# A change to a kernel

A Trainium2 kernel in raw Bass. Each change is traced through the code before it is run; then its result is given, and at the end why.

## The inputs

From the reference program:

~~~python
D_MODEL = 1024
BATCH = 1
SEQ = 512
DEPTH = 1
HEAD_DIM = 64
N_BRANCHES = 4
BRANCH_WIDTH = D_MODEL // 4
A_HEADS = BRANCH_WIDTH // HEAD_DIM
A_PATTERNS = ((128, 1), (512, 4), (2048, 16))
A_BLOCK = 128
B_HEADS = BRANCH_WIDTH // HEAD_DIM
B_LATENT = D_MODEL // 16
IDX_HEADS = 8
IDX_DIM = 32
TOPK_MAX = 256
TOPK_DIV = 4
Q_BLOCK = 128
C_HEADS = 4
C_KEY_DIM = 32
C_VAL_DIM = BRANCH_WIDTH // C_HEADS
C_GATE_RANK = 16
C_GATE_TAU = 16.0
C_CHUNK = 64
D_HEADS = 4
D_HEAD_SIZE = BRANCH_WIDTH // D_HEADS
D_DECAY_RANK = 16
D_ICLR_RANK = 16
D_GATE_RANK = 32
D_GN_EPS = 64e-5
D_IN_WIDTH = 3 * BRANCH_WIDTH + D_DECAY_RANK + D_ICLR_RANK + D_GATE_RANK
RPB_BUCKETS = 32
RPB_MAX_DIST = 2048
RPB_HEADS = A_HEADS + B_HEADS
MOE_GROUPS = 4
MOE_PER_GROUP = 8
MOE_EXPERTS = MOE_GROUPS * MOE_PER_GROUP
MOE_TOPK = 2
MOE_HIDDEN = 256
DN_ALPHA = (2 * DEPTH) ** 0.25
DN_BETA = (8 * DEPTH) ** -0.25
LN_EPS = 1e-5
IN_WIDTH = sum(w for _, w in IN_SPLITS)
DEPTH_2 = 2
GRID_W = 64
def setup_inputs(seed=0):
    out = dict(first_inputs(seed))
    for name, value in second_inputs(seed + 1).items():
        if name != "x":
            out[name + "_2"] = value
    return out
def setup_inputs(seed=0):
    import zlib
    import numpy as np
    out = dict(_drawn_inputs(seed))
    spreads = {}
    factors = {'b_kv_gain': 3.473,
     'c_norm_gain': 3.212,
     'd_w2': 3.517,
     'd_a0': 3.596,
     'd_k_k': 8.0,
     'd_k_a': 3.297,
     'd_gn_w': 4.162,
     'd_gn_b': 8.0,
     'router_g_bias': 6.278,
     'router_e_bias': 6.493,
     'norm_mem_g_2': 8.0,
     'ret_norm_g_2': 6.73,
     'pool_scale_2': 4.256,
     'na_q_norm_g_2': 8.0,
     'na_k_norm_g_2': 8.0,
     'na_rpb_2': 56.615,
     'mem_q_norm_g_2': 8.0,
     'mem_k_norm_g_2': 8.0,
     'norm_ffn_g_2': 2.965}
    for name, (base, spread) in spreads.items():
        noise = np.random.default_rng([zlib.crc32(name.encode()), seed]).standard_normal(out[name].shape)
        drawn = base * np.exp(spread * noise) if base else spread * noise
        out[name] = __import__('jax').numpy.asarray(drawn.astype(out[name].dtype))
    for name, factor in factors.items():
        out[name] = (out[name] * factor).astype(out[name].dtype)
    return out
~~~

## The kernel

This version passes the check below. Parts that the changes do not touch are left out, as marked.

~~~python
import math
from contextlib import ExitStack, contextmanager
import numpy as np
import concourse.bass as bass
from concourse import mybir
F32 = mybir.dt.float32
F32R = mybir.dt.float32r
ALU = mybir.AluOpType
ACT = mybir.ActivationFunctionType
AX = mybir.AxisListType
SEQ, D, FF, LAYERS, EXPERTS = 512, 1024, 2816, 2, 32
KT = D // 128
# ... lines 13 to 22 left out
MOE_CHUNKS = 3
# ... lines 24 to 26 left out
OVERFLOW = 2 * (-(-(2 * SEQ // (ROWS + 1)) // 2))
BASE_PASSES, OVER_PASSES = EXPERTS // 2, OVERFLOW // 2
PASSES = BASE_PASSES + OVER_PASSES
PASS_KINDS = ["base", "base"] + (OVER_PASSES - 1) * ["base", "over", "base"] + ["over"]
PASS_ORDER = [(kind, PASS_KINDS[:n].count(kind)) for n, kind in enumerate(PASS_KINDS)]
PASS_CHUNKS = 6
# ... lines 33 to 59 left out
class Order:
    def __init__(self, engine, sem):
        self.engine, self.sem, self.n = engine, sem, 0
    def __call__(self, instruction):
        instruction.then_inc(self.sem, 1)
        self.n += 1
        self.engine.wait_ge(self.sem, self.n)
class Stream:
    def __init__(self, nc, ctx, dram):
        self.dram = dram
        self.raw = ctx.enter_context(nc.sbuf_tensor("w_raw", [128, SLOTS, CHUNK], F32))
        self.hi = self.lo = None
        self.zero = ctx.enter_context(nc.sbuf_tensor("w_zero", [128, 1], F32))
        self.loaded = [ctx.enter_context(nc.semaphore(f"w_loaded{s}")) for s in range(SLOTS)]
        self.rounded = ctx.enter_context(nc.semaphore("w_rounded"))
        self.split = ctx.enter_context(nc.semaphore("w_split"))
        self.used = ctx.enter_context(nc.semaphore("w_used"))
# ... lines 77 to 116 left out
    def subtract(self, engine, upto=None):
        upto = self.to_split if upto is None else upto
        for c in range(self.n_split, upto):
            s = c % SLOTS
            engine.wait_ge(self.rounded, self.turn + (c + 1))
            engine.tensor_tensor(self.lo[:, s, :], self.raw[:, s, :], self.hi[:, s, :].bitcast(F32),
                                 ALU.subtract).then_inc(self.split, 1)
        self.n_split = upto
    def take(self, pe, n=1):
        c, b = divmod(self.blocks, 16)
        assert b + n <= 16
# ... lines 128 to 157 left out
class EarlyGates:
    def __init__(self, k, nc, ctx, first_chunk, tiles, banks, out):
        self.k, self.first, self.tiles, self.banks, self.out = k, first_chunk, tiles, banks, out
        self.loaded = [ctx.enter_context(nc.semaphore(f"gate_w_loaded{s}")) for s in range(2)]
        self.x_in = ctx.enter_context(nc.semaphore("gate_x_in"))
        self.made = ctx.enter_context(nc.semaphore("gate_made"))
        self.copied = ctx.enter_context(nc.semaphore("gate_copied"))
        self.stored = [ctx.enter_context(nc.semaphore(f"gate_stored{s}")) for s in range(2)]
# ... lines 166 to 203 left out
    def end(self, sp):
        assert self.n_stored == self.tiles
        for s in self.stored:
            sp.wait_ge(s, 8 * self.tiles)
    def check(self):
        assert self.n_copied == self.tiles and self.blocks == KT * self.tiles
@contextmanager
def stage(k, *names, drained=False):
    nc = k.nc
    with ExitStack() as ctx:
        sems = [ctx.enter_context(nc.semaphore(n)) for n in names]
# ... lines 215 to 221 left out
def memory(k, **shapes):
    with ExitStack() as ctx:
        out = []
        for name, shape in shapes.items():
# ... lines 226 to 229 left out
            out.append(ctx.enter_context(k.nc.sbuf_tensor(f"{name}_{k.tensors}", [128, *shape], dt)))
# ... lines 231 to 435 left out
def merge(k, scale_residual, x_dram, early, early_dram, tail):
    ws = k.ws
    late = [u for u in range(4 * KT) if u not in early]
    with memory(k, yh=("r", KT, SEQ), yl=("r", KT, SEQ), mh=("r", KT, SEQ), ml=("r", KT, SEQ), sig=(2, SEQ),
# ... lines 440 to 443 left out
        assert ws.blocks % 16 == 0 and (KT * len(late) + 8 * KT) % 16 == 0
# ... lines 445 to 636 left out
def attention(k, units, outs, probt, strip_loads=(), gates=None, kept=None):
    steps = len(units) // 2
    assert all(a["rows"] == slice(0, 64) and b["rows"] == slice(64, 128) and a["cols"] == b["cols"] and a["n"] == b["n"]
# ... lines 640 to 642 left out
    assert all(u["bias"] is not None or u["scale"] == 1.0 for u in units)
# ... lines 644 to 1273 left out
    before = lambda c, n: SETS * (c // 2) + n
# ... lines 1275 to 1463 left out
                            step(last)
                elif n == 7:
                    last = dve.tensor_copy(ln["s2"][:, :, :], four(bank[2][:, :]))
                elif n <= 11:
                    last = dve.tensor_tensor(ln["x"], ln["x"], four(bank[0][:, :]), ALU.add)
                elif n == 12:
                    last = dve.tensor_copy(ln["rr"].rearrange("p (h v) -> p h v", h=4)[:, 0:4:2, :],
                                           bank[1][:, 0:128].rearrange("p (h v) -> p h v", h=2))
                elif n == 13:
                    last = dve.tensor_copy(ln["uu"], bank[3][:, 0:256])
                else:
                    b = bank[2][:, 0:128].rearrange("p (a t) -> p a t", a=2)
                    if c:
                        step(dve.tensor_tensor(z[:, :, :], z[:, :, :], b, ALU.add))
                    else:
                        step(dve.tensor_copy(z[:, :, :], b))
                    step(dve.tensor_scalar(z[:, 0, :], z[:, 0, :], zs[:, 0, c:c + 1], None, ALU.mult))
                    last = dve.tensor_scalar(z[:, 1, :], z[:, 1, :], zs[:, 1, c:c + 1], None, ALU.mult)
                last.then_inc(taken[c % 2], 1)
def moe(k, gain1, bias1, gain2, bias2):
    ws = k.ws
    c0 = FIRST_CHUNKS - EARLY_CHUNKS
    expert0 = FIRST_CHUNKS
    assert ws.n_loaded == c0 and ws.n_split == c0 and ws.blocks == 16 * c0
    ws.skipped, ws.limit = EARLY_CHUNKS + EXPERTS * MOE_CHUNKS, None
    ws.plan(0)
    ws.to_load = c0 + SLOTS
    ident, ones, up, numbers = const(k, "ident"), const(k, "ones"), const(k, "up"), const(k, "count")
    route_bias = k.mats1[:, 512:548]
    four = lambda name: const(k, name).rearrange("p (q e) -> p q e", q=4)
    norm_names = norm_programs(k, k.res, gain1, bias1, k.eps[:, 0:1], True, (None,) * 5, out=k.res)[0]
    with memory(k, ring=(RING - RELOADED - 4, CHUNK), work=(13 * SEQ,), xt=(3, KT * 128), xtm=(4, D),
                router=(KT, 36), lg=(4, 36), pick=(4, 4), m=(4, 8), le=(4, 32), wide=(4, 32), hot=(2, 4, 32),
                gates=(2, 4), mask=(4, 32), rank=(4, 32), per=(4, 32), cmp=(OVERFLOW, 32), at=(8, 8),
                slot=(2, PASSES), weight_row=(MOE_CHUNKS, OVERFLOW), stats=(4, 12), moments=(4, 4), ids=("i", 2, PASSES),
                weight_ids=("i", MOE_CHUNKS, OVERFLOW)) as (
            ring, work, xt, xtm, router, lg, pick, m, le, wide, hot, gates, mask, rank, per, cmp, at, slot,
            weight_row, stats, moments, ids, weight_ids), \
            stage(k, "router_in", "logits_ready", "exp_ready", "best_ready", "rows_turned", "rows_out", "rows_stored",
                  "mask_ready", "ranks_ready", "places_ready", "slots_ready", "weights_placed", "ids_ready", "vector_order",
                  *(f"chunk_in{n}" for n in range(RING)), "g_used", "x_cleared",
                  "x_turned", "x_low", "x_high", "silu_ready", "mixed", "turned",
                  "turned_copied", "y_ready", "y_low", "y_high", "picked_in0", "picked_in1", "picked_in2", "picked_in3", "summed_y",
                  "rstd_done", "normed", "back_turned", "res_ready", "res_ready2", "tail_square_used", "tail_log_ready", "squared_rows", "params_in", *norm_names, drained=True) as (
                block, router_in, logits_ready, exp_ready, best_ready, rows_turned, rows_out, rows_stored,
                mask_ready, ranks_ready, places_ready, slots_ready, weights_placed, ids_ready, order,
                chunk_in0, chunk_in1, chunk_in2, chunk_in3, chunk_in4, chunk_in5, chunk_in6, chunk_in7, chunk_in8,
                chunk_in9, chunk_in10, chunk_in11, chunk_in12, chunk_in13, chunk_in14, chunk_in15, chunk_in16, g_used, x_cleared,
                x_turned, x_low, x_high, silu_ready, mixed, turned,
                turned_copied, y_ready, y_low, y_high, picked_in0, picked_in1, picked_in2, picked_in3, summed_y,
                rstd_done, normed, back_turned, res_ready, res_ready2, square_used, log_ready, squared_rows, params_in, *norm_sems):
        nrm = work[:, :].rearrange("p (a n) -> p a n", n=SEQ)
        norm = norm_programs(k, k.res, gain1, bias1, k.eps[:, 0:1], True,
                             (nrm[:, 0:2, :], nrm[:, 0:3, :], nrm[:, 3, :], nrm[:, 4, :], nrm[:, 5:13, :]),
                             out=k.res)[1]
        half_of_res = lambda a: k.res[:, 4 * a:4 * a + 4, :].rearrange("p a n -> p (a n)")
        slots = [ws.raw[:, 0, :], ws.raw[:, 1, :], *(k.before_halves[:, n, :] for n in range(RELOADED)),
                 *(ring[:, n, :] for n in range(RING - RELOADED - 4)), half_of_res(0), half_of_res(1)]
        assert len(slots) == RING
        chunk_in = [chunk_in0, chunk_in1, chunk_in2, chunk_in3, chunk_in4, chunk_in5, chunk_in6, chunk_in7, chunk_in8,
                    chunk_in9, chunk_in10, chunk_in11, chunk_in12, chunk_in13, chunk_in14, chunk_in15, chunk_in16]
        over_in = k.over_in
        number = lambda b, part, side: PASS_CHUNKS * b + 2 * part + side
        buffer_of = lambda b, part, side: number(b, part, side) % RING
        gathered, scattered = k.gathered, k.scattered
        picked_in = [picked_in0, picked_in1, picked_in2, picked_in3]
        x_rows = [work[:, D * s:D * s + D] for s in range(3)]
        y_rows = [work[:, D * s:D * s + D] for s in (3, 4)]
        small = [work[:, 5 * D + 256 * s:5 * D + 256 * s + 256] for s in range(6)]
        silu, mid, hid = small[0:2], small[2:4], small[4:6]
        first_y = [ring[:, 2, 0:D], ring[:, 2, D:2 * D], x_rows[0], x_rows[1]]
        second_y = [ring[:, 0, 0:D], ring[:, 0, D:2 * D], ring[:, 1, 0:D], ring[:, 1, D:2 * D]]
        row_hot = [work[:, 3 * D + 128 * n:3 * D + 128 * n + 128] for n in range(8)]
        block_hot = [work[:, 4 * D + PASSES * n:4 * D + PASSES * n + PASSES] for n in range(8)]
        squares = [work[:, D * n:D * n + D].rearrange("p (t n) -> p t n", n=128) for n in (2, 3)]
        halves = [slice(0, SEQ), slice(SEQ, 2 * SEQ)]
        tile = lambda t: slice(128 * t, 128 * t + 128)
        side_rows = [slice(ROWS * s, ROWS * s + ROWS) for s in range(2)]
        columns_of = lambda t, side: slice(128 * t + ROWS * side, 128 * t + ROWS * side + ROWS)
        column = [n if kind == "base" else BASE_PASSES + n for kind, n in PASS_ORDER]
# ... lines 1544 to 1550 stand in the diff
                engine.wait_ge(chunk_in[own % RING], 16 * loads)
        def wait_used(engine, c):
            b, part = c // PASS_CHUNKS, c % PASS_CHUNKS // 2
            if part < 2:
                engine.wait_ge(g_used, 2 * b + part + 1)
            else:
                engine.wait_ge(y_ready, 2 * b + 2)
        def wait_released(engine, b, part, side):
            if number(b, part, side) >= RING:
                wait_used(engine, number(b, part, side) - RING)
        @block.sync
        def _(sp):
            def load(b, part):
                for side in range(2):
                    wait_released(sp, b, part, side)
                    e = PASS_ORDER[b][1] + BASE_PASSES * side
                    n = buffer_of(b, part, side)
                    sp.dma_start(slots[n], ws.dram[expert0 + MOE_CHUNKS * e + part, :, :]).then_inc(chunk_in[n], 16)
            sp.dma_start(router[:, :, :], k.dram["router"]).then_inc(router_in, 16)
            base = [(b, part) for b in range(PASSES) if PASS_ORDER[b][0] == "base" for part in range(MOE_CHUNKS)]
            early = [p for p in base if number(*p, 1) < RING - 2]
            assert base[:len(early)] == early
            for b, part in early:
                load(b, part)
            for q in range(4):
                sp.wait_ge(rows_out, 2 * q + 2)
                sp.dma_start(k.rows_dram[128 * q:128 * q + 128, :], xtm[:, q, :]).then_inc(rows_stored, 16)
            sp.wait_ge(rows_turned, 8)
            for b, part in base[len(early):]:
                load(b, part)
            for slot_of_raw in range(SLOTS):
                wait_used(sp, max(range(slot_of_raw, PASSES * PASS_CHUNKS, RING)))
            ws.load(sp)
            for s in range(2):
                sp.wait_ge(scattered[s], 16 * ((PASSES + 1 - s) // 2))
            for q in range(4):
                for p, y in ((0, first_y), (1, second_y)):
                    r = SEQ * p + 128 * q
                    sp.dma_start(y[q], k.picked_dram[r:r + 128, :]).then_inc(picked_in[q], 16)
            ws.to_load = c0 + SLOTS + 1
            ws.load(sp)
            sp.dma_start(k.par2[:, :], k.dram["params2"][0, :, :]).then_inc(params_in, 16)
            sp.wait_ge(params_in, 16)
        @block.gpsimd
        def _(pool):
            weight_rows = ws.dram.rearrange("c p n -> (c p) n")
            def gather(b):
                if b < 3:
                    if b == 0:
                        pool.wait_ge(x_cleared, 1)
                        pool.wait_ge(ids_ready, 1)
                        pool.wait_ge(rows_stored, 64)
                else:
                    pool.wait_ge(x_turned, 2 * b - 4)
                pool.indirect_dma_start(x_rows[b % 3], None, k.rows_dram,
                                        bass.IndirectOffsetOnAxis(ids[:, 0, column[b]:column[b] + 1], 0),
                                        bounds_check=SEQ - 1, oob_is_err=False).then_inc(gathered[b % 3], 16)
            def load_over(b):
# ... lines 1609 to 1633 stand in the diff
        @block.tensor
        def _(pe):
            norm["tensor_start"](pe, *norm_sems)
            pe.wait_ge(router_in, 16)
            for t in range(KT):
                norm["tensor"](pe, t, *norm_sems)
                for q in range(4):
                    last = pe.matmul(k.bank[4 + q][:, 0:36], k.res[:, t, tile(q)], router[:, t, :], start=t == 0,
                                     stop=t == KT - 1)
            last.then_inc(logits_ready, 1)
            for n in range(8):
                if n >= 2:
                    pe.wait_ge(rows_out, n - 1)
                for t in range(4):
                    last = pe.transpose(k.bank[2 + n % 2][:, tile(t)], k.res[:, 4 * (n % 2) + t, tile(n // 2)], ident)
                last.then_inc(rows_turned, 1)
            pe.wait_ge(mask_ready, 1)
            for q in range(4):
                for r in range(q):
                    pe.matmul(k.bank[0][:, 32 * q:32 * q + 32], ones, mask[:, r, :], start=r == 0, stop=False)
                pe.matmul(k.bank[0][:, 32 * q:32 * q + 32], up, mask[:, q, :], start=q == 0, stop=True)
            for q in range(4):
                last = pe.matmul(k.bank[1][:, 0:32], ones, mask[:, q, :], start=q == 0, stop=q == 3)
            last.then_inc(ranks_ready, 1)
            pe.wait_ge(places_ready, 2)
            for n in range(8):
                last = pe.matmul(k.bank[4][:, 0:PASSES], row_hot[n], block_hot[n], start=n == 0, stop=n == 7)
            last.then_inc(slots_ready, 1)
            def gate_up(b):
                out = k.bank[b % 2]
                for part in range(2):
                    for side in range(2):
                        wait_chunk(pe, b, part, side)
                    pe.wait_ge((x_low, x_high)[part], b + 1)
                    for t in range(4 * part, 4 * part + 4):
                        for side in range(2):
                            g = slots[buffer_of(b, part, side)]
                            last = pe.matmul(out[side_rows[side], :], xt[:, b % 3, columns_of(t, side)],
                                             g[:, SEQ * (t % 4):SEQ * (t % 4) + SEQ], start=t == 0, stop=t == KT - 1)
                    last.then_inc(g_used, 1)
            def turn_rows(b):
                pe.wait_ge(gathered[b % 3], 16 * (b // 3 + 1))
                if b:
                    pe.wait_ge(x_low, b)
                    pe.wait_ge(x_high, b)
                for half in range(2):
                    for t in range(4):
                        last = pe.transpose(k.bank[2 + half][:, tile(t)], x_rows[b % 3][:, tile(4 * half + t)], ident)
                    last.then_inc(x_turned, 1)
            def down(b):
                pe.wait_ge(turned_copied, b + 1)
                for side in range(2):
                    wait_chunk(pe, b, 2, side)
                if b:
                    pe.wait_ge(y_low, b)
                    pe.wait_ge(y_high, b)
                for half in range(2):
                    for u in range(2):
                        for side in range(2):
                            d = slots[buffer_of(b, 2, side)]
                            last = pe.matmul(k.bank[4 + half][side_rows[side], :], hid[b % 2][:, columns_of(u, side)],
                                             d[:, D * u + SEQ * half:D * u + SEQ * half + SEQ], start=u == 0,
                                             stop=u == 1)
                    last.then_inc(y_ready, 1)
            def turn_hidden(b):
                pe.wait_ge(mixed, b + 1)
                for u in range(2):
                    last = pe.transpose(k.bank[6][:, tile(u)], mid[b % 2][:, tile(u)], ident)
                last.then_inc(turned, 1)
            turn_rows(0)
            turn_rows(1)
            for b in range(PASSES):
                gate_up(b)
                if b:
                    down(b - 1)
                if b + 2 < PASSES:
                    turn_rows(b + 2)
                turn_hidden(b)
            down(PASSES - 1)
            def sum_squares(q):
# ... lines 1714 to 1719 left out
            for q in range(4):
                pe.wait_ge(normed, q + 1)
                if q == 0:
                    pe.wait_ge(y_low, PASSES)
                    pe.wait_ge(y_high, PASSES)
# ... lines 1725 to 1732 left out
        def _(act):
# ... lines 1734 to 1757 left out
            for b in range(PASSES):
# ... lines 1759 to 1762 left out
                if b + 2 < PASSES:
                    rows_low(b + 2)
            y_out_low(PASSES - 1)
# ... lines 1766 to 1797 left out
        def _(dve):
# ... lines 1799 to 1838 left out
            count, over, upto, base = (per[:, j, :] for j in range(4))
            rk, ob, ex, turn, row, blk, side, spans = (at[:, j, :] for j in range(8))
# ... lines 1841 to 1849 left out
            step(dve.tensor_reduce(over, held_by, AX.X, ALU.add))
            step(dve.tensor_tensor_scan(upto, ones[:, 0:32], over, 0.0, ALU.mult, ALU.add))
            step(dve.scalar_tensor_tensor(base, upto, EXPERTS - 1.0, over, ALU.add, ALU.subtract))
# ... lines 1853 to 1859 left out
            for of, out in ((base, ob), (numbers[:, 0:32], ex)):
# ... lines 1861 to 1873 left out
            step(dve.tensor_scalar(side, blk, float(BASE_PASSES), None, ALU.is_ge))
            step(dve.tensor_scalar(spans, blk, float(EXPERTS), None, ALU.is_ge))
            step(dve.tensor_tensor(row, row, spans, ALU.subtract))
            step(dve.tensor_scalar(spans, blk, float(EXPERTS + OVER_PASSES), None, ALU.is_ge))
            step(dve.tensor_tensor(row, row, side, ALU.add))
            step(dve.scalar_tensor_tensor(blk, side, -float(BASE_PASSES), blk, ALU.mult, ALU.add))
            step(dve.tensor_tensor(row, row, spans, ALU.add))
            step(dve.scalar_tensor_tensor(blk, spans, -float(OVER_PASSES), blk, ALU.mult, ALU.add))
# ... lines 1882 to 1886 left out
            held = work[:, 4 * D:4 * D + 8 * PASSES].rearrange("p (b e) -> p b e", e=PASSES)
            step(dve.tensor_tensor(held, first(PASSES), spread8(blk, PASSES), ALU.is_equal))
            dve.tensor_tensor(held, held, spread8(const(k, "ids"), PASSES), ALU.mult).then_inc(places_ready, 1)
            dve.wait_ge(slots_ready, 1)
            step(dve.tensor_scalar(slot[:, 0, :], k.bank[4][:, 0:PASSES], float(NOWHERE), None, ALU.add))
# ... lines 1892 to 1917 left out
            for b in range(PASSES):
# ... lines 1919 to 1922 left out
                if b + 2 < PASSES:
# ... lines 1924 to 1926 left out
            y_out_high(PASSES - 1)
# ... lines 1928 to 1944 left out
def prepare(k, i, par, eps, pj, rv, nv, mk, mv, work, lgam, bias_dram):
# ... lines 1946 to 1948 left out
    assert ws.blocks == 16 * chunk0 and ws.to_split == chunk0 + 12
# ... lines 1950 to 1963 left out
    with memory(k, made=(2, 512), tab=(60,), rcol=(4,), region=(4 * n_pad,), memh=("r", KT, 256),
# ... lines 1965 to 1968 left out
        half_names, halves = halve_programs(k, lambda t: par("mix", t), lambda engine, t: None)
        with stage(k, "mats_in", "mem_in", "tables_in", "strips_in", "share_in", "tab_in", "sel_in0", "sel_in1",
# ... lines 1971 to 1984 left out
            def select_rows(engine, c):
                engine.dma_start(made[64:96, c % 2, :], k.dram["na_rows"][:, 512 * c:512 * c + 512]).then_inc(
# ... lines 1987 to 2360 left out
def merge_and_feed_forward(k, gain, next_gain, eps, next_params, out):
# ... lines 2362 to 2365 left out
    with memory(k, ha=("r", nf, SEQ), hb=("r", nf, SEQ)) as (fh, fl):
        yh, yl, mh, ml = fh[:, 0:KT, :], fh[:, KT:2 * KT, :], fl[:, 0:KT, :], fl[:, KT:2 * KT, :]
        sig, part, silu = k.yb[:, 0:3, :], k.yb[:, 3:5, :], k.yb[:, 5:7, :]
# ... lines 2369 to 2380 left out
        assert ws.blocks % 16 == 0 and 10 * units % 16 == 0
# ... lines 2382 to 2387 left out
        with stage(k, "gate_ready", "gate_scaled", "sigmoid_ready", "branch_ready", "banks_free", "branch_rounded",
# ... lines 2389 to 2399 left out
            halves = halve_programs(k, gain, lambda engine, t: engine.wait_ge(out_added, t + 1))[1]
            next_halves = halve_programs(k, next_gain, lambda engine, t: engine.wait_ge(down_added, t + 1))[1]
# ... lines 2402 to 2480 left out
                act.wait_ge(tile_done, KT)
                act.dma_start(k.par2[:, :], next_params).then_inc(params_in, 16)
                for j in range(nf):
                    round_until(at_rows + 16 * j + KT)
                    act.wait_ge(act_scaled, j + 1)
                    act.activation(silu[:, j % 2, :], silu[:, j % 2, :], ACT.Silu).then_inc(silu_ready, 1)
                    act.wait_ge(lin_read, j + 1)
                    act.activation(fh[:, j, :], mid, ACT.Copy).then_inc(row_rounded, 1)
                if out is None:
                    act.preload_act_table_set("natural_log_exp_and_others")
                    act.wait_ge(params_in, 16)
                for t in range(KT):
                    round_until(at_down + nf * (t + 1))
                    if out is None:
                        next_halves["scalar"](act, t, *next_sems)
                        end_root["scalar"](act, t, *end_sems)
                if out is None:
                    end_root["scalar_end"](act, *end_sems)
            @block.vector
            def _(dve):
                step = Order(dve, order)
                def scale_gate(u):
                    dve.wait_ge(gate_ready, u + 1)
                    dve.tensor_tensor(sig[:, u % 3, :], k.bank[u % 4][:, :], k.rstd, ALU.mult).then_inc(gate_scaled, 1)
                for t in range(KT):
                    dve.wait_ge(branch_rounded, t + 1)
                    dve.tensor_tensor(yl[:, t, :], k.yb[:, t, :], yh[:, t, :].bitcast(F32), ALU.subtract).then_inc(
                        branch_split, 1)
                dve.wait_ge(branch_split, KT)
                scale_gate(0)
                scale_gate(1)
                for dt in range(KT):
                    for n in range(4):
                        u = 4 * dt + n
                        if u + 2 < units:
                            scale_gate(u + 2)
                        dve.wait_ge(sigmoid_ready, u + 1)
                        dve.wait_ge(branch_ready, u + 1)
                        dve.tensor_tensor(part[:, 0 if n == 0 else 1, :], sig[:, u % 3, :], k.bank[4 + u % 4][:, :],
                                          ALU.mult).then_inc(banks_free, 1)
                        dve.wait_ge(banks_free, u + 1)
                        if n == 3:
                            step(dve.tensor_tensor(mh[:, dt, :], part[:, 0, :], part[:, 1, :], ALU.add))
                        if n:
                            step(dve.tensor_tensor(part[:, 0, :], part[:, 0, :], part[:, 1, :], ALU.add))
                    dve.tensor_tensor(ml[:, dt, :], part[:, 0, :], mh[:, dt, :].bitcast(F32), ALU.subtract).then_inc(
                        merged, 1)
                    dve.wait_ge(merged, dt + 1)
                for dt in range(KT):
                    w_out["vector"](dve, dt, *out_sems)
                    root["vector"](dve, dt, *root_sems)
                    halves["vector"](dve, dt, *tile_sems)
                dve.wait_ge(rstd_ready, 1)
                for j in range(nf):
                    dve.wait_ge(act_ready, j + 1)
                    dve.tensor_tensor(silu[:, j % 2, :], ffn_bank(j, 0)[:, :], k.rstd, ALU.mult).then_inc(act_scaled, 1)
                    dve.wait_ge(lin_ready, j + 1)
                    dve.wait_ge(silu_ready, j + 1)
                    dve.tensor_tensor(mid, silu[:, j % 2, :], ffn_bank(j, 1)[:, :], ALU.mult).then_inc(lin_read, 1)
                    dve.wait_ge(row_rounded, j + 1)
                    dve.tensor_tensor(fl[:, j, :], mid, fh[:, j, :].bitcast(F32), ALU.subtract).then_inc(halved, 1)
                    dve.wait_ge(halved, j + 1)
                if out is None:
                    dve.wait_ge(params_in, 16)
                for dt in range(KT):
                    down["vector"](dve, dt, *down_sems)
                    if out is None:
                        end_root["vector"](dve, dt, *end_sems)
                        next_halves["vector"](dve, dt, *next_sems)
def drain_weights(k, c0):
    ws = k.ws
    end = c0 + LAYERS * LAYER_CHUNKS
    with stage(k) as (block,):
        @block.sync
        def _(sp):
            for c in (end + 1, end + 2):
                sp.wait_ge(ws.loaded[c % SLOTS], 16 * (c // SLOTS + 1))
def build(nc, dram):
    with ExitStack() as ctx:
        k = Kernel(nc, dram)
# ... lines 2561 to 2567 stand in the diff
        k.bias_once = nc.dram_tensor("distance_bias_once", (8, 1024), F32, kind="Internal").ap()
        bias_dram = nc.dram_tensor("distance_bias", (8, 128, 1024), F32, kind="Internal").ap()
        k.rows_dram = nc.dram_tensor("token_rows", (SEQ, D), F32, kind="Internal").ap()
        k.picked_dram = nc.dram_tensor("picked_rows", (2 * SEQ, D), F32, kind="Internal").ap()
        grid_dram = nc.dram_tensor("grid_bias", (60, 4096), F32, kind="Internal").ap()
        gate_dram = nc.dram_tensor("early_gates", (len(EARLY), 128, SEQ), F32, kind="Internal").ap()
        k.gates = EarlyGates(k, nc, ctx, PROJECT_CHUNKS, len(EARLY),
                             [7 if 7 <= j < 10 else 6 + j % 2 for j in range(len(EARLY))], gate_dram)
        k.ws.limit = PROJECT_CHUNKS
        k.rstd = k.mats1[:, 0:SEQ]
        with halves_of_activations(k), memory(k, yb=(KT, SEQ), first_consts=(CONSTS - KEPT,)) as (k.yb, k.first_consts):
            with memory(k, pj=(T1_TILES, SEQ), av=(4, 256), cv=(4, 256)) as (pj, av, cv):
                with halves_of_weights(k), memory(k, rows=(1024,), tab=(8,), bias_rows=(1024,)) as (
                        rows, tab, bias_rows):
                    project(k, T1_TILES, pj, [(av, 256), (cv, 256)], first=split_start(k),
                            aside=distance_bias(k, bias_dram, rows, tab, bias_rows))
                k.ws.blocks, k.ws.skipped = 16 * PROJECT_CHUNKS, EARLY_CHUNKS
                k.ws.limit = FIRST_CHUNKS - EARLY_CHUNKS
                with memory(k, whole_x=(KT, SEQ), gate_rows=(2, SEQ)) as (k.gates.x, k.gates.rows):
                    mixers_ab(k, pj, av, bias_dram)
                    mixer_c(k, pj, cv)
                    tail = mixer_d(k, pj, av, cv)
                    k.gates.check()
            with halves_of_weights(k):
                merge(k, ALPHA, k.dram["xT"], EARLY, gate_dram, tail)
        with memory(k, before_halves=(RELOADED, CHUNK)) as k.before_halves:
            pass
        ctx.enter_context(halves_of_weights(k))
        par = lambda n, j: k.par1[:, P1[n] + j:P1[n] + j + 1]
        moe(k, lambda t: par("ln_g", t), lambda t: par("ln_b", t), lambda t: par("ln_g", 8 + t),
            lambda t: par("ln_b", 8 + t))
        ctx.enter_context(halves_of_activations(k))
        c0 = k.ws.blocks // 16
        for i in range(LAYERS):
            layer(k, i, grid_dram, k.dram["outT"] if i == LAYERS - 1 else None)
            assert k.ws.blocks == 16 * (c0 + (i + 1) * LAYER_CHUNKS)
        drain_weights(k, c0)
def fm_blocks(w):
    k, f = w.shape
    return w.reshape(k // 128, 128, f // 128, 128).transpose(2, 0, 1, 3).reshape(-1, 128, 128)
def tm_blocks(w):
    k, f = w.shape
    return w.reshape(k // 128, 128, f // 128, 128).transpose(0, 2, 1, 3).reshape(-1, 128, 128)
def first_gates(gate, branch):
    g, b = gate_and_branch(gate, branch)
    return g[EARLY].reshape(-1, 128, 128), merge_blocks(gate, branch, EARLY)
def gate_and_branch(gate, branch):
    g = gate.reshape(8, 128, 4, 8, 128).transpose(3, 2, 0, 1, 4).reshape(32, 8, 128, 128)
    b = branch.reshape(4, 2, 128, 8, 128).transpose(3, 0, 1, 2, 4).reshape(32, 2, 128, 128)
    return g, b
def merge_blocks(gate, branch, early=()):
    g, b = gate_and_branch(gate, branch)
    return np.concatenate([(g if what == "gate" else b)[u] for what, u in merge_order(early)])
def pair_blocks(a, b):
    x = fm_blocks(a).reshape(-1, 8, 128, 128)
    y = fm_blocks(b).reshape(-1, 8, 128, 128)
    return np.stack([x, y], axis=1).reshape(-1, 128, 128)
def weight_stream(v):
    w = v["w_in"][0]
    off = dict(aq=0, ak=256, av=512, bq=768, ckv=1024, iq=1088, ik=1344, iw=1376, cq=1384, ck=1512, cv=1640,
               ca=1896, cg=1912, dr=2168, dk=2424, dv=2680, dw=2936, da=2952, dg=2968, gate=3000)
    def cols(name, n):
        return w[:, off[name]:off[name] + n]
    low = np.zeros((D, 128), np.float32)
    low[:, 0:16] = cols("dw", 16)
    low[:, 32:48] = cols("da", 16)
    low[:, 64:96] = cols("dg", 32)
    low[:, 96:112] = cols("ca", 16)
    low[:, 112:120] = cols("iw", 8)
    fm = np.concatenate([cols("aq", 256), cols("ak", 256), cols("bq", 256), cols("iq", 256), cols("ckv", 64),
                         cols("ckv", 64)] + [cols("ik", 32)] * 4 + [low, cols("cq", 128), cols("ck", 128),
                         cols("cg", 256), cols("dr", 256), cols("dk", 256), cols("dv", 256)], axis=1)
    early, rest = first_gates(cols("gate", 4 * D), v["w_branch"][0])
    parts = [fm_blocks(fm), tm_blocks(cols("av", 256)), tm_blocks(cols("cv", 256)), np.zeros((8, 128, 128), np.float32),
             early, rest, fm_blocks(v["w_out"][0])]
    for e in range(EXPERTS):
        parts.append(tm_blocks(np.concatenate([v["moe_w_gate"][0, e], v["moe_w_up"][0, e]], axis=1)))
        parts.append(tm_blocks(v["moe_w_down"][0, e]))
    for l in range(LAYERS):
        w2 = v["w_in_2"][l]
# ... lines 2648 to 2656 left out
    assert s.shape[0] == 16 * (CHUNKS + SPARE)
# ... lines 2658 to 2783 left out
def kernel(**inputs):
# ... lines 2785 to 2788 left out
    dram = {k: nc.dram_tensor(k, x.shape, F32, kind="ExternalInput").ap() for k, x in arrays.items()}
    dram["outT"] = nc.dram_tensor("outT", (128, 8, SEQ), F32, kind="ExternalOutput").ap()
# ... lines 2791 to 2794 left out
~~~

## The check

Each version is built for the chip and then run in the instruction-level simulator with its race detector on. The run must end, and the outputs must be finite and agree with the reference within bounds. A version can fail by a data race, a semaphore race, a deadlock, NaN or inf, wrong values, a read of memory that it has not written, or a refusal by the build. The simulator fills memory that was never written with NaN and refuses most reads of bytes that still belong to an earlier tile.

## Change 1, to the kernel above

~~~diff
--- before.py
+++ after.py
@@ -1544,7 +1544,7 @@
         def wait_chunk(engine, b, part, side):
             kind, n = PASS_ORDER[b]
             if kind == "over":
-                engine.wait_ge(over_in[2 * part + side], 16 * (n + 1))
+                engine.wait_ge(over_in[PASS_CHUNKS * (n % 2) + 2 * part + side], 16 * (n // 2 + 1))
             else:
                 own = number(b, part, side)
                 loads = sum(PASS_ORDER[c // PASS_CHUNKS][0] == "base" for c in range(own % RING, own + 1, RING))
@@ -1609,25 +1609,30 @@
                 for part in range(MOE_CHUNKS):
                     for side in range(2):
                         wait_released(pool, b, part, side)
-                        o = PASS_ORDER[b][1] + OVER_PASSES * side
+                        n = PASS_ORDER[b][1]
+                        o = n + OVER_PASSES * side
                         pool.indirect_dma_start(slots[buffer_of(b, part, side)], None, weight_rows,
                                                 bass.IndirectOffsetOnAxis(weight_ids[:, part, o:o + 1], 0),
                                                 bounds_check=128 * (expert0 + MOE_CHUNKS * EXPERTS) - 1,
-                                                oob_is_err=False).then_inc(over_in[2 * part + side], 16)
+                                                oob_is_err=False).then_inc(
+                                                    over_in[PASS_CHUNKS * (n % 2) + 2 * part + side], 16)
             def scatter(b):
                 pool.wait_ge(y_low, b + 1)
                 pool.wait_ge(y_high, b + 1)
                 pool.indirect_dma_start(k.picked_dram, bass.IndirectOffsetOnAxis(ids[:, 1, column[b]:column[b] + 1], 0),
                                         y_rows[b % 2], None, bounds_check=2 * SEQ - 1,
                                         oob_is_err=False).then_inc(scattered[b % 2], 16)
+            assert all(kind == "base" for kind, _ in PASS_ORDER[:3])
             for b in range(3):
                 gather(b)
             pool.wait_ge(weights_placed, 1)
+            for b in range(3, 5):
+                gather(b)
             for b in range(PASSES):
-                if b + 3 < PASSES:
-                    gather(b + 3)
-                if b + 2 < PASSES and PASS_ORDER[b + 2][0] == "over":
-                    load_over(b + 2)
+                if b + 5 < PASSES:
+                    gather(b + 5)
+                if b + 3 < PASSES and PASS_ORDER[b + 3][0] == "over":
+                    load_over(b + 3)
                 scatter(b)
             pool.wait_ge(g_used, 2 * PASSES)
             ws.divide(pool)
@@ -2561,7 +2566,7 @@
         k.bank = [ctx.enter_context(nc.psum_tensor(f"bank{b}", [128, 512], F32)) for b in range(8)]
         k.ws = Stream(nc, ctx, dram["weights"])
         k.gathered = [ctx.enter_context(nc.semaphore(f"gathered{n}")) for n in range(3)]
-        k.over_in = [ctx.enter_context(nc.semaphore(f"over_in{n}")) for n in range(PASS_CHUNKS)]
+        k.over_in = [ctx.enter_context(nc.semaphore(f"over_in{n}")) for n in range(2 * PASS_CHUNKS)]
         k.scattered = [ctx.enter_context(nc.semaphore(f"scattered{n}")) for n in range(2)]
         k.res, k.consts, k.par1, k.par2, k.mats1, k.mats2, k.eps = ctx.enter_context(memory(
             k, res=(KT, SEQ), consts=(KEPT,), par1=(P1_COLS,), par2=(P2_COLS,), mats1=(548,), mats2=(256,), eps=(6,)))
~~~

### Trace

1. The diff, hunk by hunk.
- `wait_chunk`: an over pass waits on `over_in[PASS_CHUNKS * (n % 2) + 2 * part + side]` at `16 * (n // 2 + 1)`.
- `load_over`: names `n` and increments the same new index by 16. Source, slot and `weight_ids` column `o` are unchanged.
- Pool program: an assert on `PASS_ORDER[:3]`. `gather(3)` and `gather(4)` are hoisted after `weights_placed`. In the loop, gathers run 5 ahead (was 3) and over loads 3 ahead (was 2).
- `build`: `over_in` grows from 6 to 12 semaphores.

2. Pass order. `BASE_PASSES` is 16. `PASS_KINDS` has 2 + 2(`OVER_PASSES` - 1) base entries, so 16 bases imply `OVER_PASSES` = 8 and `PASSES` = 24. Over passes are 3, 6, 9, 12, 15, 18, 21 and 23, with n = 0..7. Passes 0, 1 and 2 are base, so the assert holds. The loop loads pass 3 at b = 0, pass 6 at b = 3, pass 21 at b = 18 and pass 23 at b = 20. Each over pass is loaded exactly once.
Gathers: 0, 1, 2, then 3, 4, then 5..23 for b = 0..18. Each is issued once and in order.

3. New semaphore indices. The largest is 6·1 + 2·2 + 1 = 11, within 12. For n = 0 the wait is 16 on set 0; n = 1, 16 on set 1; n = 2, 32 on set 0; n = 7, 64 on set 1 after n = 1, 3, 5, 7. Waiter and incrementer agree.

4. Can the increments of n and n + 2 overlap on one semaphore? The Trainium skill's DMA page warns that two in-flight DMAs sharing a semaphore can satisfy a count early. Take pass 3 (n = 0) and pass 9 (n = 2). The first load of pass 9 has number 54, and 54 - 17 = 37 is pass 6 part 0, so Pool waits `g_used` >= 13. PE reaches `gate_up(6)` only after `gate_up(3)` and `down(3)`, which contain all waits of pass 3. The closest pair is pass 18 (n = 5) and pass 23 (n = 7): number 138 - 17 = 121 is pass 20 part 0, wait `g_used` >= 41. `gate_up(20)` follows `down(18)`, which sits in PE trip 19. Part 0 and later parts are all covered by that wait.
The pair 21 and 23 is only two passes apart: loads for pass 23 may start after part 0 of pass 20, while the loads of 21 may be unconsumed. Those have n = 6 and n = 7, so different sets. The parity split closes exactly this case.

5. Ring slots. `RING` is 17 from `chunk_in0..16`. For pass 3 the numbers are 18..23, whose predecessors are 1..6:
- 1: pass 0 part 0, `g_used` >= 1.
- 2, 3: pass 0 part 1, `g_used` >= 2.
- 4, 5: pass 0 part 2, `y_ready` >= 2.
- 6: pass 1 part 0, `g_used` >= 3.
`wait_released` is called before each write, whatever the lookahead. The semaphores are raised by the last PE matmul that reads the slot, after PE waited for the old load. Base loads from sync into the same slot use the same chain: chunk c waits for c - 17 to be used, and that use followed its `wait_chunk`, over or base. So there is no unordered pair between the Pool and sync queues. Slots 15 and 16, over `k.res`, are first filled by sync after `rows_turned` >= 8; an over load reaching them must wait for that chunk's use.

6. Does the earlier over load deadlock Pool? In trip b, Pool blocks in `load_over(b + 3)` until `y_ready` >= 2b + 2 (`down(b)`) and `g_used` >= 2b + 3 (`gate_up(b + 1)`), before `scatter(b)` is issued. The question is whether PE needs `scatter(b)` to get there. PE runs `gate_up(b + 1)`, then `down(b)`. `down(b)` needs `y_low` and `y_high` >= b, thus outputs of pass b - 1. With two `y_rows`, output b - 1 reuses the buffer of pass b - 3, whose scatter was issued in trip b - 3. Even output b needs only scatter b - 2. The exact waits of `y_out_low` and `y_out_high` are left out, but the two-buffer scheme does not need a scatter of the same pass.
`gate_up(b + 1)` needs its weights: if over, they were issued in trip b - 2; if base, sync needs uses around pass b - 2. Concretely, b = 0: `gate_up(1)` uses base chunks loaded early, and `down(0)` has `if b:` false for the y waits. At b = 20: `gate_up(21)` has loads from trip 18, and `down(20)` needs output 19, which reuses the buffer of pass 17. Neither waits on `scatter(20)`.

7. Do the deeper gathers deadlock? `gather(b + 5)` waits `x_turned` >= 2b + 6, which is `turn_rows(b + 2)`, in PE trip b after `gate_up(b)` and `down(b - 1)`. For b = 0: `gather(3)` needs 2 and `gather(4)` needs 4, both from the two turns ahead of the PE loop, fed by gathers 0 and 1. `gather(5)` needs 6, from `turn_rows(2)`, fed by gather 2, after `gate_up(0)`. Neither touches an over load. For b = 3: `gather(8)` needs `turn_rows(5)`, after `gate_up(3)`; pass 3's weights were issued in trip 0. For b = 18: `gather(23)` needs `turn_rows(20)`, after `gate_up(18)`, loaded in trip 15. `turn_rows(b + 2)` also needs `x_low` and `x_high` >= b + 2, copies of pass b + 1, placed by the printed `rows_low(b + 2)` pattern in the preceding ACT trip. That trip's outputs need at most scatters from several trips back. No cycle.

8. Is `x_rows` overwritten early? Gather 5 writes `x_rows[2]`, last read by `turn_rows(2)`, whose second `x_turned` increment reaches 6, exactly the count awaited. Same for gathers 3 and 4 at counts 2 and 4. `gathered[b % 3]`: the next increment follows the turn that already waited for the previous one, so each count has one source. Rows skipped by the bound keep finite bytes of pass b - 3 in the same buffer, as the rotation by 3 is unchanged.

9. Index reads. `gather(3)` and `gather(4)` read `ids`, covered by `ids_ready` in `gather(0)`. `load_over(3)` reads `weight_ids` after `pool.wait_ge(weights_placed, 1)`, which remains ahead of the loop. An out-of-bounds weight row leaves the earlier chunk in the slot, already written since number >= 17 implies a previous load.

10. The tail. Every over load is awaited by PE; the final reads into `ring` and `x_rows` follow all `scattered` waits, which follow every pass's outputs. `pool.wait_ge(g_used, 2 * PASSES)` and `ws.divide` are untouched.

11. Semaphore budget. The printed `moe` names are about 57 plus a few `norm_names`; `Stream`, `EarlyGates`, `gathered`, 12 `over_in` and `scattered` add roughly 30. That is near 95 of the 256 the Trainium skill states, before those of left-out lines. Other stages' totals are partly left out, but six more leaves ample room where it can be counted.

12. Weighing. No SBUF or PSUM size changes and no new operand form appears. The riskiest new access is the over load of pass 23 issued while pass 21's may be pending. It is closed by the parity index in `over_in`, with `wait_released` guarding the bytes. The remaining risk lies in the left-out output waits on ACT and DVE. The forecast is a pass.

Verdict before the run: it passes the check (chance of passing: 88 in 100).

### Result

The version passed the check. It also gave the right result on a Trainium2 chip.

## Why change 1 passed

A near version failed with a semaphore race:

~~~text
SemaphoreRace: PE (I-7434) waits for semaphore $108 over_in0 >= 112, which can be met by Pool (I-6188) (incremented it to 112) and also by Pool (I-6222) (incremented it to 128): on hardware the wait may pass after either.
~~~

From that version to this one:

~~~diff
--- before.py
+++ after.py
@@ -1545,5 +1545,5 @@
             kind, n = PASS_ORDER[b]
             if kind == "over":
-                engine.wait_ge(over_in[2 * part + side], 16 * (n + 1))
+                engine.wait_ge(over_in[PASS_CHUNKS * (n % 2) + 2 * part + side], 16 * (n // 2 + 1))
             else:
                 own = number(b, part, side)
@@ -1610,9 +1610,11 @@
                     for side in range(2):
                         wait_released(pool, b, part, side)
-                        o = PASS_ORDER[b][1] + OVER_PASSES * side
+                        n = PASS_ORDER[b][1]
+                        o = n + OVER_PASSES * side
                         pool.indirect_dma_start(slots[buffer_of(b, part, side)], None, weight_rows,
                                                 bass.IndirectOffsetOnAxis(weight_ids[:, part, o:o + 1], 0),
                                                 bounds_check=128 * (expert0 + MOE_CHUNKS * EXPERTS) - 1,
-                                                oob_is_err=False).then_inc(over_in[2 * part + side], 16)
+                                                oob_is_err=False).then_inc(
+                                                    over_in[PASS_CHUNKS * (n % 2) + 2 * part + side], 16)
             def scatter(b):
                 pool.wait_ge(y_low, b + 1)
@@ -2565,5 +2567,5 @@
         k.ws = Stream(nc, ctx, dram["weights"])
         k.gathered = [ctx.enter_context(nc.semaphore(f"gathered{n}")) for n in range(3)]
-        k.over_in = [ctx.enter_context(nc.semaphore(f"over_in{n}")) for n in range(PASS_CHUNKS)]
+        k.over_in = [ctx.enter_context(nc.semaphore(f"over_in{n}")) for n in range(2 * PASS_CHUNKS)]
         k.scattered = [ctx.enter_context(nc.semaphore(f"scattered{n}")) for n in range(2)]
         k.res, k.consts, k.par1, k.par2, k.mats1, k.mats2, k.eps = ctx.enter_context(memory(
~~~

The version could most easily have broken at over passes 21 and 23 (n = 6 and 7), the one adjacent pair two passes apart. With lookahead 3, `load_over(23)` runs in Pool trip 20. Its first chunk is number 138; `wait_released` asks for the use of 121, pass 20 part 0, so `g_used` >= 41. `gate_up(20)` supplies that before PE waits for pass 21.

The near version keeps one set, `over_in[2 * part + side]`. Its message names this pair: `over_in0 >= 112` is 16·7, pass 21; the increment to 128 is pass 23. Here `PASS_CHUNKS * (n % 2)` puts them on different semaphores. Same-set neighbours stay ordered: 18 and 23 meet `g_used` >= 41, after `down(18)`. The deciding rule is in the message: a wait must not be one that can be met by one increment and also by a later one; here the increment to 128 is ordered neither after the wait nor after the increments the wait counts. The Trainium skill's DMA page gives the same hazard for DMAs in flight that share a semaphore.

In the old kernel `load_over(23)` came after `scatter(20)`, whose `y_low` wait likely implies `down(20)`, hence after `gate_up(21)`. That explains `over_in0`. For part 2 the printed waits are `y_ready` >= 42 on side 0 (142 - 17 = 125) and `g_used` >= 43 on side 1 (143 - 17 = 126), both met before `down(21)`; what protected that pair there is not shown.

The trace in hindsight. Step 4 decided it: it named passes 21 and 23 and closed them with the parity index, the same pair the near version's message gives. The recounts agree: 138 - 17 = 121, `g_used` >= 41, highest index 11, and 57 printed `moe` names before `norm_names`. Step 6 rested on the left-out waits of `y_out_low` and `y_out_high`, and step 11 on partly left-out totals. The simulator pass settles the deadlock doubt of steps 6 and 7 for the simulated run, and the build settles the semaphore budget; the chip's right result is reported separately.

To carry over. When DMA loads that share a completion semaphore are issued further ahead, find the closest pair of uses, irregular tail included, and check that a wait the issuer passes before the later load, its release wait or another, follows the consumer's wait for the earlier one, or the earlier load's completion; where none does, giving the two separate semaphores is a cure.
